# A change to a kernel

A Trainium2 kernel in raw Bass. Each change is traced through the code before it is run; then its result is given, and at the end why.

## The inputs

From the reference program:

~~~python
D_MODEL = 1024
BATCH = 1
SEQ = 512
DEPTH = 2
DEC_BATCH = 8
DEC_SEQ = 4
PAST_LEN = 2048
PAGE_SIZE = 128
H_A = 4
DK_A = 64
DV_A = 128
GATE_RANK = 16
GATE_TAU = 16.0
CHUNK = 64
H_B = 8
P_B = 64
N_B = 64
G_B = 2
CONV_W = 4
D_B = H_B * P_B
CONV_DIM = D_B + 2 * G_B * N_B
POOL_WINDOWS = (2, 4, 8, 16)
POOL_GROUP = 128
D_C = len(POOL_WINDOWS) * POOL_GROUP
POOL_BUF = max(POOL_WINDOWS) - 1
H_D = 8
HD_D = 64
D_D = H_D * HD_D
MOBA_BLOCK = 256
MOBA_TOPK = 3
MOBA_QBLOCK = 32
ROT_DIM = HD_D // 4
ROPE_THETA = 500000.0
N_GROUPS = 4
EXP_PER_GROUP = 8
TOP_FINE = 2
D_EXPERT = 256
D_AB_OUT = H_A * DV_A + D_B
D_CD_OUT = D_C + D_D
DN_ALPHA = (2 * DEPTH) ** 0.25
DN_BETA = (8 * DEPTH) ** -0.25
LN_EPS = 1e-5
RMS_EPS = 1e-6
kernel_name = 'hybrid_gla_ssd_pool_moba_hmoe_step'
~~~

The reference program's inputs, by name, type and shape:

~~~text
x_prompt: float32 [1, 512, 1024]
x_sample: float32 [8, 4, 1024]
state_gla: float32 [8, 4, 64, 128]
state_ssm: float32 [8, 8, 64, 64]
state_conv: float32 [8, 3, 768]
state_pool: float32 [8, 15, 512]
cache_k: float32 [160, 128, 8, 64]
cache_v: float32 [160, 128, 8, 64]
page_table: int32 [8, 16]
ab_w_in: float32 [1024, 2840]
ab_w_gate2: float32 [16, 256]
ab_b_gate: float32 [256]
ab_gla_norm: float32 [128]
ab_conv_w: float32 [4, 768]
ab_conv_b: float32 [768]
ab_dt_bias: float32 [8]
ab_a_log: float32 [8]
ab_d_skip: float32 [8]
ab_ssm_norm: float32 [512]
ab_w_out: float32 [1024, 1024]
cd_w_in: float32 [1024, 2048]
cd_w_pool: float32 [4, 128, 128]
cd_pool_scale: float32 [512]
cd_w_out: float32 [1024, 1024]
moe_w_coarse: float32 [2, 1024, 4]
moe_b_coarse: float32 [2, 4]
moe_w_fine: float32 [2, 4, 1024, 8]
moe_b_fine: float32 [2, 4, 8]
moe_w_gate_up: float32 [2, 4, 8, 1024, 512]
moe_w_down: float32 [2, 4, 8, 256, 1024]
ln_g: float32 [2, 2, 1024]
ln_b: float32 [2, 2, 1024]
~~~

## The kernel

This version passes the check below. Parts that the changes do not touch are left out, as marked.

~~~python
from contextlib import ExitStack
import numpy as np
import concourse.bass as bass
from concourse import mybir
F32 = mybir.dt.float32
I32 = mybir.dt.int32
ALU = mybir.AluOpType
ACT = mybir.ActivationFunctionType
AX = mybir.AxisListType
D = 1024
KD = D // 128
SEQ, NB, NS = 512, 8, 4
NTOK = SEQ + NB * NS
TILES = [(t, 128) for t in range(4)] + [(4, NB * NS)]
ORDER = TILES[4:] + TILES[:4]
ALPHA = 4 ** 0.25
LN_EPS, RMS_EPS = 1e-5, 1e-6
HALVED_EPS = LN_EPS * 4 / ALPHA ** 2
# ... lines 19 to 22 left out
NE, SLOT, DE = 32, 64, 256
NPAIR = (NE + (2 * NTOK - NE) // SLOT + 1) // 2
NTILE = 2 * NPAIR
ROWS = 640
FAR = 8192.0
# ... lines 28 to 35 left out
def constants():
# ... lines 37 to 61 left out
    parts["first"] = np.broadcast_to(places()[None, 0:64] + 1, (128, 64))
    parts["m128"] = np.broadcast_to(128 * np.arange(NPAIR + 1)[None, :], (128, NPAIR + 1))
    tok = p[:, None] + 128 * np.arange(5)
    parts["valid"] = tok < NTOK
    dest = np.concatenate([tok, tok + ROWS], axis=1)
    parts["dest"] = np.where(np.tile(tok < NTOK, 2), dest - FAR, 0)
# ... lines 68 to 91 left out
    def add(self, ins):
        ins.then_inc(self.sem, 1)
        self.n += 1
    def wait(self):
        self.eng.wait_ge(self.sem, self.n)
    def step(self, ins):
        self.add(ins)
        self.wait()
class Scope(ExitStack):
# ... lines 101 to 108 left out
    def sem(self, name):
        if f"{self.name}_{name}" in self.kept:
            return self.kept[f"{self.name}_{name}"]
        sem = self.enter_context(self.nc.semaphore(f"{self.name}_{name}"))
# ... lines 113 to 141 left out
def load_rows(sp, y, y_dram, y_in, tiles):
    for t, P in tiles:
        for k in range(2):
            row = ROWS * k + tok0(t)
# ... lines 146 to 151 left out
def final_stage(nc, name, C, X, xT, y_dram, E, out):
    with Scope(nc, name) as s:
# ... lines 154 to 189 left out
        def _(dve):
# ... lines 191 to 205 left out
            def centre(i):
# ... lines 207 to 209 left out
                c.step(V.scalar_tensor_tensor(out=X[:P, t, :], in0=y[t][:P, 0, :], scalar=mv[:P, t, 0:1], in1=g[:P, :],
                                              op0=ALU.subtract, op1=ALU.mult))
# ... lines 212 to 268 left out
def mixer_ab(nc, A, C, consts, X, xT, pages, kpages, row, wide, back, ahead):
    HALF = NTOK // 2
    with Scope(nc, "ab") as s:
        w = [x[:, :].rearrange("p (k n) -> p k n", k=KD) for x in wide] + [s.sb("w2", [128, KD, 512])]
        I = MixerInputs(A, s)
# ... lines 274 to 802 left out
        def _(pool):
            def of_sequences(first, n, width):
                return C("bmask")[0:32, first:first + n].unsqueeze(2).to_broadcast([32, n, width])
# ... lines 806 to 818 left out
        def _(dve):
# ... lines 820 to 996 left out
            for t, P in TILES:
# ... lines 998 to 1000 left out
                V.scalar_tensor_tensor(out=logit[:P, t, 0:256], in0=p[:P, 0:256], scalar=-1.0, in1=I.bg[:P, 0:256],
                                       op0=ALU.mult, op1=ALU.subtract).then_inc(by_dve, 1)
# ... lines 1003 to 1040 left out
            c.step(V.tensor_scalar(prow[:, :], prow[:, :], float(PAGE), C("pidx"), ALU.mult, ALU.add))
# ... lines 1042 to 1100 left out
            for h in range(2):
                dve.wait_ge(projected, h + 1)
                for q in range(4):
                    x = X[0:32, 4, 512 * h + 128 * q:512 * h + 128 * q + 128]
                    V.scalar_tensor_tensor(out=x, in0=x, scalar=ALPHA, in1=(pa, pb)[h][32 * q:32 * q + 32, 0:128],
                                           op0=ALU.mult, op1=ALU.add)
            turned(4)
def rank(V, c, dst, val, gt, eq, lt):
# ... lines 1109 to 1112 left out
    c.add(V.tensor_tensor(gt, m_val, n_val, ALU.is_gt))
# ... lines 1114 to 1117 left out
class Experts:
    RING = 7
    def __init__(self, nc, A, M, l, X, wide):
        self.tokof = M.sb("tokof", [128, NPAIR], I32)
        self.dest = M.sb("dest", [128, NPAIR], I32)
        self.share = M.sb("share", [128, NPAIR])
# ... lines 1124 to 1147 left out
               .then_inc(self.up_in[h][n // 2 % 4], 16)
    def load_down(self, eng, n):
        row = (self.l * NE + n) * 128
        eng.dma_start(self.wd[n % self.RING][:, :], self.w_dn[row:row + 128, :]).then_inc(self.down_in[n // 2 % 4], 16)
    def reload_up(self, eng, p, half_used, multiplied):
        for h, used in enumerate((half_used, multiplied)):
            eng.wait_ge(used, p + 1)
            for n in self.after(p):
                self.load_up(eng, n, (h,))
    def reload_down(self, eng, p, projected):
        eng.wait_ge(projected, p + 1)
        for n in self.after(p):
            self.load_down(eng, n)
    def load_down_part(self, eng, n, half, landed):
        row = (self.l * NE + n) * 128
        cols = slice(512 * half, 512 * half + 512)
        eng.dma_start(self.wd[n % self.RING][:, :].rearrange("p (j d) -> p j d", j=2)[:, :, cols],
                      self.w_dn[row:row + 128, :].rearrange("p (j d) -> p j d", j=2)[:, :, cols]).then_inc(landed, 16)
    def fill(self, eng):
        for i in range(2):
            for h in range(2):
                for a in range(2):
                    self.load_up(eng, 2 * i + a, (h,))
            for a in range(2):
                self.load_down(eng, 2 * i + a)
        self.load_up(eng, 4)
        self.load_down(eng, 4)
    def rows(self, pool, xd, i, landed):
        pool.indirect_dma_start(out=self.xg[i % 4][:, :], out_offset=None, in_=xd,
                                in_offset=bass.IndirectOffsetOnAxis(ap=self.tokof[:, i:i + 1], axis=0),
                                bounds_check=NTOK - 1, oob_is_err=False).then_inc(landed, 16)
def settle_parts(nc, s, place, C, X, lng, lnb, ln_T, mixT, w_dram, l, w_router, b_router, lg, xT, rows, E, back, done, ahead, first, old=None):
    gb = E.wd[5][:, 0:2 * D].rearrange("p (a n) -> p a n", a=2)
    w = E.w_out
    st, mv = place("st", [128, 5, 2, 6]), place("mv", [128, 5, 2])
    rstd, nmr, eps = place("rstd", [128, 5]), place("nmr", [128, 5]), place("eps", [128, 1])
    wr, br = place("wr", [128, KD, 36]), place("br", [128, 36])
    gbT, wrg, wrb = place("gbT", [128, 2, KD]), place("wrg", [128, KD, 36]), place("wrb", [128, 72])
    csum, cbias, shift = place("csum", [128, 36]), place("cbias", [128, 36]), place("shift", [128, 36])
    gt8, eq8 = place("gt8", [128, 8, 8]), place("eq8", [128, 8, 8])
    r4, r8 = place("r4", [128, 4]), place("r8", [128, 8])
    mx4, mx8, v2, lead = (place(x, [128, 1]) for x in ("mx4", "mx8", "v2", "lead"))
    sel, sel4, pick = place("sel", [128, 8]), place("sel4", [128, 8, 4]), place("pick", [128, 8])
    dif, ssum, pgrp = place("dif", [128, 5, 5]), place("ssum", [128, 5]), place("pg", [128, 5])
    As, A12 = place("As", [128, 2, 5, 32]), place("A12", [128, 5, 32])
    own, own2 = place("own", [128, 2, 32]), place("own2", [128, 2, 32])
    rsel, bsel = place("rsel", [128, 2, 5]), place("bsel", [128, 2, 5])
    hi, base, asel, pos = (place(x, [128, 10]) for x in ("hi", "base", "asel", "pos"))
    cmpT, tilesT = place("cmpT", [32, 8]), place("tilesT", [32, 1])
    away, ex, rr = place("away", [128, 32]), place("ex", [128, NTILE - NE]), place("rr", [128, 2, 10])
    to = place("to", [128, 2, NPAIR])
    gate = place("gate", [128, 2, 5])
# ... lines 1200 to 1206 stand in the diff
    pp = ahead
    def half_bank(i, h):
        if i == 0:
            return pp[2][:, 128 * h:128 * h + 128] if old else pp[h][:, 0:128]
        return pp[(2 * i + h - 2 if old else 2 * i + h) % 3][:, :]
    pt = [s.ps(f"t{i}") for i in range(2)]
    pm, pr = [s.ps(f"m{i}") for i in range(2)], s.ps("r")
    (gb_in, router_in, summed, added, dv, var_in, root, mean_in, normed, final, T_in, T_out, logits, logit_c,
     assigned, ranked, counted, positioned, placed, tiled, ex_in, ex_out, onehots, destined, shared, toks, told, blank, stored, scaled, prepared, prepared_c) = (s.sem(x) for x in (
         "gb_in", "router_in", "summed", "added", "dve_steps", "var_in", "root", "mean_in", "normed", "final",
         "T_in", "T_out", "logits", "logits_copied", "assigned", "ranked", "counted", "positioned", "placed", "tiled",
         "exp_in", "exp_out", "onehots", "destined", "shared", "toks", "told", "blank", "rows_stored", "router_scaled",
         "router_prepared", "prepared_copied"))
    w_in = [s.sem(f"w_in{h}") for h in range(2)]
    x_in = [s.sem(f"x_in{i}") for i in range(5)]
    hot, tables, picked, rows_out = (s.sem(x) for x in ("hot", "tables", "picked", "rows_out"))
    xt, x0, sl, hr = first.turned, first.x0, first.sl, first.hr
    def sync(sp):
        def router():
            sp.dma_start(wr[:, :, :], w_router[l]).then_inc(router_in, 16)
            sp.dma_start(gbT[:, :, :], ln_T).then_inc(router_in, 16)
            sp.dma_start(br[:, :], b_router[l].partition_broadcast(128)).then_inc(router_in, 16)
        router()
        if back:
            for t, P in ORDER:
                sp.dma_start(X[:P, t, :], back(t)).then_inc(x_in[t], 16)
        sp.dma_start(gb[:, 0, :], lng.partition_broadcast(128)).then_inc(gb_in, 16)
        sp.dma_start(gb[:, 1, :], lnb.partition_broadcast(128)).then_inc(gb_in, 16)
        E.fill(sp)
        for i, (t, P) in enumerate(ORDER):
            if i == 4:
                sp.wait_ge(summed, 10)
                E.load_up(sp, 5)
                E.load_up(sp, 6)
            sp.wait_ge(final, 2 * i + 2)
            sp.dma_start(rows[tok0(t):tok0(t) + P, :], X[:P, t, :]).then_inc(stored, 16)
        E.load_down(sp, 5)
        sp.wait_ge(stored, 16 * 5)
        sp.wait_ge(picked, 2)
        E.load_down(sp, 6)
    def gpsimd(pool):
        nc.gpsimd.memset(E.xg[1][:, :], 0.0).then_inc(blank, 1)
        pool.wait_ge(told, 1)
        pool.wait_ge(stored, 16 * 5)
        pool.wait_ge(xt, 1)
        E.rows(pool, rows, 1, s.kept[f"e{l}_rows1"])
        pool.wait_ge(tables, 1)
    def tensor(pe):
        def project(i, h, ks):
            t, P = ORDER[i]
            if 2 * i + h < done:
                return
# ... lines 1259 to 1270 left out
        def prepare():
            pe.wait_ge(scaled, 1)
            last = nc.tensor.matmul(pm[0][:, 0:72], C("ones"), wrb[:, :], start=True, stop=True)
# ... lines 1274 to 1283 left out
        def score(i, h):
# ... lines 1285 to 1290 left out
            for k in range(4 * h, 4 * h + 4):
                last = nc.tensor.matmul(pm[i % 2][:P, 0:36], xT[:, k, tok0(t):tok0(t) + P],
# ... lines 1293 to 1295 left out
        def count(i):
# ... lines 1297 to 1300 left out
            last = nc.tensor.matmul(pr[:, 32 * i:32 * i + 32], C("before"), mine,
                                    start=(i == 0), stop=(i == 4), skip_group_check=True)
            for j in range(i + 1, 5):
                last = nc.tensor.matmul(pr[:, 32 * j:32 * j + 32], C("ones"), mine, start=False, stop=False,
                                        skip_group_check=True)
            last.then_inc(ranked, 1)
        def totals():
            pe.wait_ge(logit_c, 4)
            pe.wait_ge(assigned, 5)
            for i in range(5):
                last = nc.tensor.matmul(pm[1][0:32, 0:8], A12[:, i, :], C("ones")[:, 0:8], start=(i == 0), stop=(i == 4))
# ... lines 1312 to 1318 left out
                if i == 4:
                    last.then_inc(picked, 1)
        full, front, second = range(KD), range(KD // 2), range(KD // 2, KD)
        if old:
            project(0, 0, full)
            project(0, 1, full)
            project(1, 0, second)
            prepare()
            project(1, 1, second)
        else:
            project(1, 1, front)
        flip(0, 0)
        flip(0, 1)
        if old:
            project(2, 0, front)
        else:
            project(1, 1, second[:2])
            prepare()
            project(1, 1, second[2:])
        score(0, 0)
        score(0, 1)
        for i in range(2, 5):
            if not old or i > 2:
                project(i, 0, front)
            flip(i - 1, 0)
            flip(i - 1, 1)
            project(i, 0, second)
            score(i - 1, 0)
            score(i - 1, 1)
            project(i, 1, front)
            count(i - 2)
            if i < 4:
                project(i, 1, second)
        flip(4, 0)
        project(4, 1, second[:2])
        score(4, 0)
        project(4, 1, second[2:])
        pe.wait_ge(added, 8)
        pick(0, (1,) if old else (0,))
        flip(4, 1)
        count(3)
        score(4, 1)
        pick(0, (0,) if old else (1,))
        pick(1)
        count(4)
        totals()
        pick(2)
        pick(3)
        pick(4)
        pe.wait_ge(tiled, 1)
        nc.tensor.matmul(pm[0][:, 0:32], tilesT[:, 0:1].to_broadcast([32, 128]), C("before")[0:32, 0:32],
                         start=True, stop=True)
        nc.tensor.matmul(pm[0][:, 32:64], tilesT[:, 0:1].to_broadcast([32, 128]), C("tri_p")[0:32, 0:32],
# ... lines 1372 to 1389 stand in the diff
        def add(i, h):
            t, P = ORDER[i]
            x = X[:P, t, 512 * h:512 * h + 512]
            if i == 0 and not old:
                V.bn_stats(st[:P, t, h, :], x).then_inc(added, 1)
                return
            if h == 0:
                dve.wait_ge(x_in[t], 16)
            dve.wait_ge(summed, 2 if old and i == 0 else 2 * i + h + 1)
            sums = [(half_bank(i, h)[:P, :], x)]
            if t == 4:
                sums = [(half_bank(0, h)[32 * q:32 * q + 32, :], x[:, 128 * q:128 * q + 128]) for q in range(4)]
            for f, part in sums:
                if old:
                    last = V.tensor_tensor(part, part, f, ALU.add)
                else:
                    last = V.scalar_tensor_tensor(out=part, in0=part, scalar=ALPHA, in1=f, op0=ALU.mult, op1=ALU.add)
            last.then_inc(added, 1)
            dve.wait_ge(added, 2 * i + h + 1)
            c.add(V.bn_stats(st[:P, t, h, :], x))
        def prepare_out():
            dve.wait_ge(prepared, 1)
            c.add(V.tensor_copy(csum[:, :], pm[0][:, 0:36]))
            V.tensor_tensor(cbias[:, :], pm[0][:, 36:72], br[:, :], ALU.add).then_inc(prepared_c, 1)
        def spread_begin(i):
            t, P = ORDER[i]
            c.wait()
            if i == 0 and not old:
                dve.wait_ge(added, 2)
            V.bn_aggr(mv[:P, t, :], st[:P, t, :, :].rearrange("p a b -> p (a b)")).then_inc(var_in, 1)
        def spread_end(i):
            t, P = ORDER[i]
            dve.wait_ge(root, i + 1)
            c.step(V.reciprocal(rstd[:P, t:t + 1], rstd[:P, t:t + 1]))
            V.tensor_scalar(nmr[:P, t:t + 1], mv[:P, t, 0:1], rstd[:P, t:t + 1], -1.0, ALU.mult, ALU.mult)\
             .then_inc(mean_in, 1)
        def shift_of(i):
            t, P = ORDER[i]
            c.wait()
            dve.wait_ge(mean_in, i + 1)
            if i == 0:
                dve.wait_ge(prepared_c, 1)
            else:
                dve.wait_ge(logit_c, i)
            c.step(V.scalar_tensor_tensor(out=shift[:P, :], in0=csum[:P, :], scalar=nmr[:P, t:t + 1], in1=cbias[:P, :],
                                          op0=ALU.mult, op1=ALU.add))
        def affine(i, halves=(0, 1)):
            t, P = ORDER[i]
            if i == 0:
                dve.wait_ge(gb_in, 32)
            for h in halves:
                x = X[:P, t, 512 * h:512 * h + 512]
                dve.wait_ge(normed, 2 * i + h + 1)
                c.step(V.tensor_tensor(x, x, gb[:P, 0, 512 * h:512 * h + 512], ALU.mult))
                V.tensor_tensor(x, x, gb[:P, 1, 512 * h:512 * h + 512], ALU.add).then_inc(final, 1)
        def choose(i):
            t, P = ORDER[i]
            dve.wait_ge(logits, i + 1)
            V.scalar_tensor_tensor(out=lg[:P, t, :], in0=pm[i % 2][:P, 0:36], scalar=rstd[:P, t:t + 1], in1=shift[:P, :],
# ... lines 1449 to 1462 left out
            for k in range(2):
                c.add(V.scalar_tensor_tensor(out=As[:P, k, t, :].rearrange("p (g e) -> p g e", g=4), in0=by_rank, scalar=float(k),
                                             in1=group, op0=ALU.is_equal, op1=ALU.mult))
        def leave(i):
# ... lines 1467 to 1470 left out
            c.add(V.tensor_tensor(dif[:P, t, 0:4], lc, mx4[:P, :].to_broadcast([P, 4]), ALU.subtract))
            c.step(V.tensor_reduce(v2[:P, :], pick[:P, :], AX.X, ALU.add))
            c.step(V.tensor_tensor(dif[:P, t, 4:5], v2[:P, :], mx8[:P, :], ALU.subtract))
# ... lines 1474 to 1479 left out
        def position(i):
# ... lines 1481 to 1485 left out
            c.step(V.tensor_tensor(own2[:, :, :], As[:, :, t, :],
                                   pr[:, 32 * i:32 * i + 32].unsqueeze(1).to_broadcast([128, 2, 32]), ALU.mult))
            c.add(V.tensor_reduce(rsel[:, :, t], own2[:, :, :], AX.X, ALU.add))
            V.scalar_tensor_tensor(out=slots[:, i, :], in0=pr[:, 32 * i:32 * i + 2], scalar=1.0, in1=A12[:, i, 0:2],
                                   op0=ALU.add, op1=ALU.mult).then_inc(positioned, 1)
        def heat(i):
# ... lines 1492 to 1494 left out
            V.tensor_tensor(G[:, i, :].rearrange("p (e n) -> p e n", e=2), slots[:, i, :].unsqueeze(2).to_broadcast([128, 2, 64]),
                            C("first").unsqueeze(1).to_broadcast([128, 2, 64]), ALU.is_equal).then_inc(hot, 1)
# ... lines 1497 to 1511 left out
        if not old:
            blanks()
        spread_begin(0)
        if not old:
            router_tables()
        add(1, 0)
        spread_end(0)
        prepare_out()
        add(1, 1)
        shift_of(0)
        for i in range(1, 5):
            affine(i - 1)
            if i > 1:
                add(i, 0)
            choose(i - 1)
            leave(i - 1)
            start_of(i - 1)
            if i >= 2:
                position(i - 2)
            if i == 4:
                for n in range(3):
                    heat(n)
            if i > 1:
                add(i, 1)
            spread_begin(i)
            if i == 4:
                position(3)
            spread_end(i)
            shift_of(i)
        choose(4)
        heat(3)
        affine(4, (0,))
        position(4)
        heat(4)
        affine(4, (1,))
        c.wait()
        start_of(4)
        dve.wait_ge(counted, 1)
        c.step(V.tensor_tensor(cmpT[:, :], pm[1][0:32, 0:8], C("m64")[0:32, :], ALU.is_gt))
        V.tensor_reduce(tilesT[:, :], cmpT[:, :], AX.X, ALU.add).then_inc(tiled, 1)
        dve.wait_ge(positioned, 5)
        r10, b10 = rsel[:, :, :].rearrange("p k t -> p (k t)"), bsel[:, :, :].rearrange("p k t -> p (k t)")
        c.add(V.tensor_scalar(hi[:, :], r10, SLOT - 0.5, None, ALU.is_gt))
        c.step(V.tensor_tensor(base[:, :], r10, b10, ALU.add))
        c.step(V.tensor_tensor(pos[:, :], hi[:, :], b10, ALU.mult))
        c.step(V.tensor_tensor(base[:, :], base[:, :], pos[:, :], ALU.subtract))
        dve.wait_ge(placed, 1)
        c.step(V.tensor_scalar(away[:, :], pm[0][:, 0:32], float(SLOT), float(SLOT * (NE - 1)), ALU.mult, ALU.add))
        c.step(V.tensor_tensor(far, As[:, :, :, :].rearrange("p k t e -> p (k t) e").rearrange("p (k a) e -> p k a e", a=2),
                               away[:, :].unsqueeze(1).unsqueeze(1).to_broadcast([128, 5, 2, 32]), ALU.mult))
        c.step(V.tensor_reduce(asel[:, :].rearrange("p (k a) -> p k a", a=2), far, AX.X, ALU.add))
        c.step(V.tensor_tensor(asel[:, :], asel[:, :], hi[:, :], ALU.mult))
        c.step(V.tensor_tensor(pos[:, :], asel[:, :], base[:, :], ALU.add))
# ... lines 1565 to 1586 stand in the diff
        c.step(V.tensor_tensor(ssum[:, :], ssum[:, :], pgrp[:, :], ALU.mult))
# ... lines 1588 to 1597 stand in the diff
                               C("tile").rearrange("p (k a) -> p k a", a=8).unsqueeze(3).to_broadcast([128, 2, 8, 32]), ALU.is_le))
        c.step(V.tensor_reduce(ex[:, :].rearrange("p (k a) -> p k a", a=8), big, AX.X, ALU.add))
        c.step(V.tensor_scalar(ex[:, :], ex[:, :], NE - 1.0, 128.0, ALU.min, ALU.mult))
        c.step(V.tensor_scalar(rr[:, 0, 0:2], ex[:, 0:2], C("pidx"), float(l * NE * 128), ALU.add, ALU.add))
        for h in range(2):
# ... lines 1603 to 1609 stand in the diff
        for i, (t, P) in enumerate(ORDER):
            for h in range(2):
                act.wait_ge(T_in, 2 * i + h + 1)
                nc.scalar.activation(xT[:, 4 * h:4 * h + 4, tok0(t):tok0(t) + P],
                                     pt[h][:, :4 * P].rearrange("p (c n) -> p c n", c=4), ACT.Copy).then_inc(T_out, 1)
            act.wait_ge(var_in, i + 1)
            nc.scalar.activation(rstd[:P, t:t + 1], mv[:P, t, 1:2], ACT.Sqrt, bias=eps[:P, :]).then_inc(root, 1)
            act.wait_ge(mean_in, i + 1)
            for h in range(2):
                x = X[:P, t, 512 * h:512 * h + 512]
                nc.scalar.activation(x, x, ACT.Identity, bias=nmr[:P, t:t + 1], scale=rstd[:P, t:t + 1])\
                  .then_inc(normed, 1)
        for h in range(2):
            act.wait_ge(picked, h + 1)
            nc.scalar.activation(E.xg[0][:, 512 * h:512 * h + 512], pp[1 + h][:, :], ACT.Copy).then_inc(rows_out, 1)
        act.wait_ge(xt, 1)
        for h in range(2):
            nc.scalar.activation(xT[:, 4 * h:4 * h + 4, 0:128], pt[h][:, :].rearrange("p (c n) -> p c n", c=4), ACT.Copy)\
              .then_inc(x0, 1)
# ... lines 1629 to 1635 stand in the diff
    by_arrival = range(2, main - 2)
    by_column_halves = E.l == 0
    parts = ((main, main + 1), (main + 1, NPAIR))
    wg, wd = E.wg, E.wd
    xg = E.xg
    xgT = [xT[:, :, 128 * i:128 * i + 128] for i in range(2)]
    sg, hh, hT = xT[:, 0, 256:256 + DE], xT[:, 1, 256:256 + DE], xT[:, 2:4, 256:384]
    pg, ph = first.pg, first.ph
    wx = [s.sem(f"extra_weights{i}") for i in range(2)]
    wxd = [s.sem(f"extra_down{i}") for i in range(2)]
    wx_second, down_second = s.sem("extra_second_half"), s.sem("last_down_second_half")
    xl = [s.sem(f"rows{i}") for i in range(4)]
    ys = [s.sem(f"kept{i}") for i in range(2)]
    all_landed = s.sem("all_landed")
    xt, gh, gu, sl, hr = first.turned, first.gh, first.gu, first.sl, first.hr
    xta, xtd, ht, htc, dh, dn, yc = (s.sem(x) for x in ("x_act", "x_dve", "h_T", "h_copied", "down_half", "down", "y_copied"))
    def tiles_of(eng):
        return eng.value_load(E.extra[0:1, 0:1], min_val=0, max_val=NTILE - NE)
    def gpsimd(pool):
        def rows(i):
            if i >= 4:
                pool.wait_ge(yc, i - 3)
            E.rows(pool, xd, i, xl[i % 4])
        def weights(i):
            before = (main - 2 - E.l, main - 1)[i - main] if i < main + 2 else i - 2
            pool.wait_ge(gu, before + 1)
            pool.wait_ge(dn, before + 1)
            if i == main:
                pool.wait_ge(E.up_in[1][(main - 1) % 4], 32 * ((main - 1) // 4 + 1))
            if i == main:
                for h, got in enumerate((wx[0], wx_second)):
                    for a in range(2):
                        nc.gpsimd.indirect_dma_start(out=wg[E.slot(i, a)][:, 2048 * h:2048 * h + 2048], out_offset=None, in_=E.w_halves,
                                                     in_offset=bass.IndirectOffsetOnAxis(ap=E.half_at[:, h, a:a + 1], axis=0))\
                            .then_inc(got, 16)
            for dst, src, got in ((wg, E.w_gu, wx), (wd, E.w_dn, wxd))[i == main:]:
                for a in range(2):
                    at = 2 * (i - main) + a
                    nc.gpsimd.indirect_dma_start(out=dst[E.slot(i, a)][:, :], out_offset=None, in_=src,
                                                 in_offset=bass.IndirectOffsetOnAxis(ap=E.widx[:, at:at + 1], axis=0))\
                        .then_inc(got[i % 2], 16)
        def scatter(i):
            pool.wait_ge(yc, i + 1)
            nc.gpsimd.indirect_dma_start(out=yd, in_=Y[i % 2][:, :], in_offset=None,
                                         out_offset=bass.IndirectOffsetOnAxis(ap=E.dest[:, i:i + 1], axis=0),
                                         bounds_check=2 * ROWS - 1, oob_is_err=False).then_inc(ys[i % 2], 16)
        def landed(n):
            for i in range(2):
                pool.wait_ge(ys[i], 16 * ((n - i + 1) // 2))
        rows(2)
        rows(3)
        tiles = tiles_of(pool)
        for i in range(main - 3):
# ... lines 1689 to 1701 left out
        with pool.If(tiles > 2):
# ... lines 1703 to 1705 left out
            for i in range(main + 1, NPAIR):
                if i + 2 < NPAIR:
# ... lines 1708 to 1710 left out
            landed(NPAIR)
        pool.sem_inc(all_landed, 1)
    def sync(sp):
        last = (NE - 1 - E.RING) // 2
# ... lines 1715 to 1738 left out
    def tensor(pe):
        def x_T(i):
            pe.wait_ge(xl[i % 4], 16 * (i // 4 + (i % 4 > 0)))
            if i == 1:
                pe.wait_ge(first.x0, 2)
# ... lines 1744 to 1750 left out
        def gate_up(i, h):
            if i < main:
                pe.wait_ge(E.up_in[h][i % 4], 32 * (i // 4 + 1))
            elif h == 0:
                pe.wait_ge(wx[i % 2], 32 * ((i - main) // 2 + 1))
            elif i == main:
                pe.wait_ge(wx_second, 32)
            if h == 0:
                pe.wait_ge(xta, i)
                pe.wait_ge(xtd, i)
                if i >= 2:
                    pe.wait_ge(hr, i - 1)
            for j in range(4 * h, 4 * h + 4):
                for a in range(2):
                    last = nc.tensor.matmul(pg[i % 2][64 * a:64 * a + 64, :], xgT[i % 2][:, j, 64 * a:64 * a + 64],
                                            wg[E.slot(i, a)][:, j * 512:(j + 1) * 512],
                                            start=(j == 0), stop=(j == KD - 1))
            last.then_inc((gh, gu)[h], 1)
        def h_T(i):
            pe.wait_ge(hr, i + 1)
            if i >= 1:
                pe.wait_ge(htc, i)
            hv = hh.rearrange("r (p j) -> r j p", j=2)
            for j in range(2):
                last = nc.tensor.transpose(ph[:, j * 128:(j + 1) * 128], hv[:, j, :], C("ident"))
            last.then_inc(ht, 1)
        def down(i):
            if i < main:
                pe.wait_ge(E.down_in[i % 4], 32 * (i // 4 + 1))
            else:
                pe.wait_ge(wxd[i % 2], 32 * ((i - main) // 2 + 1))
            pe.wait_ge(htc, i + 1)
            if i >= 1:
                pe.wait_ge(yc, i)
            for n2 in range(2):
                if by_column_halves and i == main - 1 and n2 == 1:
                    pe.wait_ge(down_second, 32)
                for j in range(2):
                    for a in range(2):
                        last = nc.tensor.matmul(py[n2][64 * a:64 * a + 64, :], hT[:, j, 64 * a:64 * a + 64],
                                                wd[E.slot(i, a)][:, j * D + n2 * 512:j * D + (n2 + 1) * 512],
                                                start=(j == 0), stop=(j == 1))
                last.then_inc((dh, dn)[n2], 1)
        def run(lo, hi):
            behind = 1 if lo == 2 else lo
            if lo > 2:
                x_T(lo)
            for i in range(lo, hi + 1):
                if i < hi:
                    gate_up(i, 0)
                if i > behind and i - 1 not in by_arrival:
                    h_T(i - 1)
                if i + 1 < hi:
                    x_T(i + 1)
                if i > behind and i - 1 not in by_arrival and i != main - 1:
                    down(i - 1)
                if i < hi:
                    gate_up(i, 1)
                if i == main - 1:
                    down(i - 1)
                if i in by_arrival:
# ... lines 1812 to 1819 stand in the diff
        run(2, main)
        tiles = tiles_of(pe)
        for (lo, hi), least in zip(parts, (0, 2)):
            with pe.If(tiles > least):
                run(lo, hi)
    def copy_x(i, half, eng, sem):
        eng.wait_ge(xt, i + 1)
        if i >= 2:
            eng.wait_ge(gu, i - 1)
        dst, src = xgT[i % 2][:, 4 * half:4 * half + 4, :], px[half][:, :].rearrange("p (j n) -> p j n", j=4)
        ins = nc.scalar.activation(dst, src, ACT.Copy) if half == 0 else nc.vector.tensor_copy(dst, src)
        ins.then_inc(sem, 1)
    def copy_y(i, dve):
        if i >= 2:
            dve.wait_ge(ys[i % 2], 16 * (i // 2))
        for half, done in enumerate((dh, dn)):
            dve.wait_ge(done, i + 1)
            part = slice(512 * half, 512 * half + 512)
            last = nc.vector.scalar_tensor_tensor(out=Y[i % 2][:, part], in0=py[half][:, :], scalar=E.share[:, i:i + 1],
                                                  in1=xg[i % 4][:, part], op0=ALU.mult, op1=ALU.add)
        last.then_inc(yc, 1)
    def scalar(act):
        def copy_h(i):
            act.wait_ge(ht, i + 1)
            if i >= 1:
                act.wait_ge(dn, i)
            nc.scalar.activation(hT, ph[:, 0:256].rearrange("p (j n) -> p j n", j=2), ACT.Copy).then_inc(htc, 1)
        def silu(i):
            act.wait_ge(gu, i + 1)
            act.wait_ge(hr, i)
            nc.scalar.activation(sg, pg[i % 2][:, 0:DE], ACT.Silu).then_inc(sl, 1)
        def run(lo, hi):
            if lo > 2:
                    copy_x(lo, 0, act, xta)
            behind = 1 if lo == 2 else lo
            for i in range(lo, hi + 1):
                if i > behind and i - 1 not in by_arrival:
                    copy_h(i - 1)
                if i + 1 < hi:
                    copy_x(i + 1, 0, act, xta)
                if i < hi:
                    silu(i)
                if i in by_arrival:
                    copy_h(i)
        copy_h(0)
        copy_x(1, 0, act, xta)
        copy_x(2, 0, act, xta)
        silu(1)
        run(2, main)
        tiles = tiles_of(act)
        for (lo, hi), least in zip(parts, (0, 2)):
            with act.If(tiles > least):
                run(lo, hi)
    def vector(dve):
        def hidden(i):
            dve.wait_ge(sl, i + 1)
            dve.wait_ge(ht, i)
            nc.vector.tensor_tensor(hh, sg, pg[i % 2][:, DE:2 * DE], ALU.mult).then_inc(hr, 1)
        def run(lo, hi):
            if lo > 2:
                    copy_x(lo, 1, dve, xtd)
            behind = 1 if lo == 2 else lo
            for i in range(lo, hi + 1):
                if i + 1 < hi:
                    copy_x(i + 1, 1, dve, xtd)
                if i > behind and i - 1 not in by_arrival and i != main - 1:
                    copy_y(i - 1, dve)
                if i < hi:
# ... lines 1888 to 1895 stand in the diff
        tiles = tiles_of(dve)
        for (lo, hi), least in zip(parts, (0, 2)):
            with dve.If(tiles > least):
                run(lo, hi)
    return sync, gpsimd, tensor, vector, scalar
class FirstPair:
    def __init__(self, nc, se, C, E, xT, pg, ph):
        self.nc, self.C, self.E, self.xT, self.pg, self.ph = nc, C, E, xT, pg, ph
        self.turned, self.x0, self.gh, self.gu, self.sl, self.hr = (se.sem(x) for x in (
            "x_T", "x_first", "gate_up_half", "gate_up", "silu", "hidden"))
    def x_T(self, pe, rows_out, px):
        pe.wait_ge(rows_out, 2)
        xv = self.E.xg[0][:, :].rearrange("r (p j) -> r j p", j=KD)
        for j in range(KD):
            last = self.nc.tensor.transpose(px[j // 4][:, (j % 4) * 128:(j % 4) * 128 + 128], xv[:, j, :], self.C("ident"))
        last.then_inc(self.turned, 1)
    def gate_up(self, pe, h):
        pe.wait_ge(self.E.up_in[h][0], 32)
        pe.wait_ge(self.x0, h + 1)
        for j in range(4 * h, 4 * h + 4):
            for a in range(2):
                last = self.nc.tensor.matmul(self.pg[0][64 * a:64 * a + 64, :], self.xT[:, j, 64 * a:64 * a + 64],
                                             self.E.wg[a][:, j * 512:(j + 1) * 512], start=(j == 0), stop=(j == KD - 1))
        last.then_inc((self.gh, self.gu)[h], 1)
    def silu(self, act):
        act.wait_ge(self.gu, 1)
        self.nc.scalar.activation(self.xT[:, 0, 256:256 + DE], self.pg[0][:, 0:DE], ACT.Silu).then_inc(self.sl, 1)
    def hidden(self, dve):
        dve.wait_ge(self.sl, 1)
        self.nc.vector.tensor_tensor(self.xT[:, 1, 256:256 + DE], self.xT[:, 0, 256:256 + DE], self.pg[0][:, DE:2 * DE], ALU.mult)\
            .then_inc(self.hr, 1)
def settle_and_experts(nc, l, C, X, lng, lnb, ln_T, mixT, w_dram, w_router, b_router, lg, xT, xd, yd, E, back, done, ahead, old, y, y_in,
                       lines, line_in, query):
    with Scope(nc, f"n{l}0") as s, Scope(nc, f"e{l}") as se:
        room = se.sb("Y", [128, 2 * D])
        at = [0]
        def place(name, shape):
            n = int(np.prod(shape[1:]))
            v = room[0:shape[0], at[0]:at[0] + n]
            at[0] += n
            assert at[0] <= 2 * D
            if len(shape) == 3:
                return v.rearrange("p (a b) -> p a b", a=shape[1])
            if len(shape) == 4:
                return v.rearrange("p (a b c) -> p a b c", a=shape[1], b=shape[2])
            return v
        first = FirstPair(nc, se, C, E, xT, ahead[0:2], ahead[2])
        (sync1, pool1, pe1, dve1, act1), px, py, unread = settle_parts(nc, s, place, C, X, lng, lnb, ln_T, mixT, w_dram, l, w_router,
                                                               b_router, lg, xT, xd, E, back, done, ahead, first, old)
        sync2, pool2, pe2, dve2, act2 = expert_parts(nc, se, C, X, E, xT, xd, yd, first, px, py, unread,
                                                     [room[:, D * i:D * i + D] for i in range(2)], y, y_in, lines, line_in, query)
        block = s.block()
        @block.sync
# ... lines 1949 to 1999 left out
def mixer_cd(nc, A, C, X, xT, pages, kpages, table, wide, jb, y, y_dram, kept, old):
# ... lines 2001 to 2003 left out
    S = [flat[:, 2048 * G:2048 * G + 2048] for G in range(2)]
    Q = flat[:, 4096:5120].rearrange("p (b c n) -> p b c n", b=NB, c=4)
    with Scope(nc, "cd") as s:
# ... lines 2007 to 2603 left out
        def _(dve):
            c, V = Count(dve, dv), nc.vector
            lt8 = C("lt8").rearrange("p (n m) -> p n m", n=8)
            def rotate(x, t):
# ... lines 2608 to 2619 left out
                c.add(V.tensor_tensor(x1, r[0], r[1], ALU.subtract))
# ... lines 2621 to 2639 left out
            def soften(G):
                c.wait()
                rank(V, c, rk[:, :], gs[:, 8 * G:8 * G + 8], gt8[:, :, :], eq8[:, :, :], lt8)
                c.step(V.tensor_scalar(rk[:, :], rk[:, :], 2.5, NEG, ALU.is_gt, ALU.mult))
# ... lines 2644 to 2670 left out
            def window(g, between=None):
# ... lines 2672 to 2688 left out
                c.add(V.scalar_tensor_tensor(out=Df[:, g, PBUF:512], in0=p_[:, 2 * PBUF:], scalar=1.0 / win,
                                             in1=u[:, 2 * PBUF:], op0=ALU.mult, op1=ALU.subtract))
                c.add(V.scalar_tensor_tensor(out=Df[:, g, 512:544].rearrange("p (b s) -> p b s", s=NS),
                                             in0=s_[:, :, PBUF:], scalar=1.0 / win, in1=us[:, :, PBUF:],
                                             op0=ALU.mult, op1=ALU.subtract))
                c.wait()
                V.tensor_tensor(Df[:, g, 0:PBUF], Df[:, g, 0:PBUF], u[:, PBUF:2 * PBUF], ALU.subtract)\
# ... lines 2696 to 2744 left out
            def restore(i):
# ... lines 2746 to 2750 left out
                c.step(V.scalar_tensor_tensor(out=x, in0=x, scalar=ALPHA, in1=gamma[:P, :], op0=ALU.mult, op1=ALU.mult))
                V.scalar_tensor_tensor(out=x, in0=beta[:P, :], scalar=ALPHA, in1=x, op0=ALU.mult, op1=ALU.add)\
# ... lines 2753 to 2841 left out
def build(nc, A, cols, ncols):
    xd = nc.dram_tensor("token_rows", [NTOK, D], F32).ap()
    xs = nc.dram_tensor("kept_rows", [NTOK, D], F32).ap()
    yd = nc.dram_tensor("expert_rows", [2 * ROWS, D], F32).ap()
# ... lines 2846 to 2855 left out
        xT = S.sb("xT", [128, KD, NTOK])
        lg = S.sb("lg", [128, 5, 36])
        wide = [S.sb(f"wide{i}", [128, KD * 512]) for i in range(2)]
        def C(name):
            return consts[:, cols[name][0]:cols[name][1]]
# ... lines 2861 to 2951 left out
~~~

## The check

Each version is built for the chip and then run in the instruction-level simulator with its race detector on. The run must end, and the outputs must be finite and agree with the reference within bounds. A version can fail by a data race, a semaphore race, a deadlock, NaN or inf, wrong values, a read of memory that it has not written, or a refusal by the build. The simulator fills memory that was never written with NaN and refuses most reads of bytes that still belong to an earlier tile.

## Change 1, to the kernel above

~~~diff
--- before.py
+++ after.py
@@ -1200,7 +1200,7 @@
     slots = place("slots", [128, 5, 2])
     G = E.xg[1][:, 0:640].rearrange("p (t n) -> p t n", t=5)
     onehot = [xT[:, n, 128:256] for n in range(8)] + [xT[:, 2 + n, 384:512] for n in range(2)]
-    ci = [xT[:, 4 + n, 256:256 + 10 * NPAIR].rearrange("p (a n) -> p a n", a=10) for n in range(3)]
+    of_pair, share_of, dest_of = (xT[:, n, 256:256 + 10 * NPAIR].rearrange("p (a n) -> p a n", a=10) for n in (6, 4, 5))
     far = xT[:, 0:5, 128:192].rearrange("p k (a n) -> p k a n", a=2)
     ge = xT[:, 7, 256:256 + 10 * (NPAIR + 1)].rearrange("p (a n) -> p a n", a=10)
     big = xT[:, 6:8, 256:512].rearrange("p k (a n) -> p k a n", a=8)
@@ -1372,18 +1372,14 @@
                          start=True, stop=True).then_inc(placed, 1)
         first.x_T(pe, rows_out, pt)
         first.gate_up(pe, 0)
+        first.gate_up(pe, 1)
         pe.wait_ge(destined, 1)
+        pe.wait_ge(shared, 1)
+        pe.wait_ge(onehots, 2)
         for n in range(10):
-            if n in (0, 8):
-                pe.wait_ge(onehots, n // 8 + 1)
-            last = nc.tensor.matmul(pm[1][:, 0:NPAIR], onehot[n], ci[2][:, n, :], start=(n == 0), stop=(n == 9))
+            last = nc.tensor.matmul(pr[:, 0:2 * NPAIR], onehot[n], xT[:, 4:6, 256 + NPAIR * n:256 + NPAIR * n + NPAIR],
+                                    start=(n == 0), stop=(n == 9))
         last.then_inc(toks, 1)
-        first.gate_up(pe, 1)
-        pe.wait_ge(shared, 1)
-        for n in range(10):
-            last = nc.tensor.matmul(pr[:, 0:NPAIR], onehot[n], ci[1][:, n, :], start=(n == 0), stop=(n == 9))
-        last.then_inc(toks, 1)
-        pe.wait_ge(tables, 1)
     def vector(dve):
         c, V = Count(dve, dv), nc.vector
         lt8 = C("lt8").rearrange("p (n m) -> p n m", n=8)
@@ -1565,22 +1561,18 @@
         c.step(V.tensor_tensor(ge[:, :, :], pos[:, :].unsqueeze(2).to_broadcast([128, 10, NPAIR + 1]),
                                C("m128").unsqueeze(1).to_broadcast([128, 10, NPAIR + 1]), ALU.is_ge))
         c.add(V.tensor_reduce(rr[:, 0, :], ge[:, :, 1:NPAIR + 1], AX.X, ALU.add))
-        c.step(V.tensor_tensor(ci[0], ge[:, :, 0:NPAIR], ge[:, :, 1:NPAIR + 1], ALU.subtract))
+        c.step(V.tensor_tensor(of_pair, ge[:, :, 0:NPAIR], ge[:, :, 1:NPAIR + 1], ALU.subtract))
         c.add(V.scalar_tensor_tensor(out=rr[:, 1, :], in0=rr[:, 0, :], scalar=-128.0, in1=pos[:, :],
                                      op0=ALU.mult, op1=ALU.add))
         c.wait()
         V.tensor_tensor(xT[:, :, 128:256], rr[:, 1, 0:8].unsqueeze(2).to_broadcast([128, 8, 128]),
                         C("iota").unsqueeze(1).to_broadcast([128, 8, 128]), ALU.is_equal).then_inc(onehots, 1)
-        V.tensor_tensor(ci[2], ci[0], C("dest").unsqueeze(2).to_broadcast([128, 10, NPAIR]), ALU.mult).then_inc(destined, 1)
+        V.tensor_tensor(dest_of, of_pair, C("dest").unsqueeze(2).to_broadcast([128, 10, NPAIR]), ALU.mult).then_inc(destined, 1)
         V.tensor_tensor(xT[:, 2:4, 384:512], rr[:, 1, 8:10].unsqueeze(2).to_broadcast([128, 2, 128]),
                         C("iota").unsqueeze(1).to_broadcast([128, 2, 128]), ALU.is_equal).then_inc(onehots, 1)
         leave(4)
         c.step(V.tensor_copy(pick[0:1, 0:1], pick[0:1, 1:2]))
         V.tensor_copy(pick[0:1, 2:3], pick[0:1, 1:2]).then_inc(ex_in, 1)
-        dve.wait_ge(toks, 1)
-        c.step(V.tensor_scalar(to[:, 0, :], pm[1][:, 0:NPAIR], FAR, None, ALU.add))
-        c.step(V.tensor_scalar(to[:, 1, :], to[:, 0, :], ROWS - 0.5, -float(ROWS), ALU.is_gt, ALU.mult))
-        V.tensor_tensor(E.tokof[:, :], to[:, 0, :], to[:, 1, :], ALU.add).then_inc(told, 1)
         dve.wait_ge(ex_out, 1)
         c.step(V.tensor_reduce(ssum[:, :], dif[:, :, 0:4], AX.X, ALU.add))
         c.step(V.tensor_scalar(pgrp[:, :], dif[:, :, 4], 1.0, None, ALU.add))
@@ -1588,10 +1580,10 @@
         c.step(V.reciprocal(gate[:, 0, :], ssum[:, :]))
         c.step(V.tensor_tensor(gate[:, 0, :], gate[:, 0, :], C("valid"), ALU.mult))
         c.step(V.tensor_tensor(gate[:, 1, :], gate[:, 0, :], dif[:, :, 4], ALU.mult))
-        V.tensor_tensor(ci[1], ci[0],
+        V.tensor_tensor(share_of, of_pair,
                         gate[:, :, :].rearrange("p k t -> p (k t)").unsqueeze(2).to_broadcast([128, 10, NPAIR]),
                         ALU.mult).then_inc(shared, 1)
-        c.add(V.tensor_copy(E.dest[:, :], to[:, 0, :]))
+        dve.wait_ge(shared, 1)
         ends = pm[0][:, 32:64]
         c.add(V.tensor_copy(E.extra[:, :], ends[0:1, 31:32]))
         c.step(V.tensor_tensor(big, ends.unsqueeze(1).unsqueeze(1).to_broadcast([128, 2, 8, 32]),
@@ -1603,7 +1595,11 @@
             c.add(V.tensor_scalar(E.half_at[:, h, :], rr[:, 0, 0:2], 2.0, float(h), ALU.mult, ALU.add))
         c.step(V.tensor_scalar(E.widx[:, :], ex[:, :], C("pidx"), float(l * NE * 128), ALU.add, ALU.add))
         first.hidden(dve)
-        dve.wait_ge(toks, 2)
+        dve.wait_ge(toks, 1)
+        c.step(V.tensor_scalar(to[:, 0, :], pr[:, NPAIR:2 * NPAIR], FAR, None, ALU.add))
+        c.step(V.tensor_scalar(to[:, 1, :], to[:, 0, :], ROWS - 0.5, -float(ROWS), ALU.is_gt, ALU.mult))
+        V.tensor_tensor(E.tokof[:, :], to[:, 0, :], to[:, 1, :], ALU.add).then_inc(told, 1)
+        c.step(V.tensor_copy(E.dest[:, :], to[:, 0, :]))
         V.tensor_scalar(E.share[:, :], pr[:, 0:NPAIR], 2 / ALPHA, None, ALU.mult).then_inc(tables, 1)
         dve.wait_ge(tables, 1)
     def scalar(act):
@@ -1629,7 +1625,6 @@
         act.wait_ge(ex_in, 1)
         nc.scalar.activation(dif[:, :, :], dif[:, :, :], ACT.Exp).then_inc(ex_out, 1)
         first.silu(act)
-        act.wait_ge(tables, 1)
     return (sync, gpsimd, tensor, vector, scalar), pt, pm, pr
 def expert_parts(nc, s, C, X, E, xT, xd, yd, first, px, py, unread, Y, y, y_in, lines, line_in, query):
     main = NE // 2
@@ -1812,8 +1807,8 @@
                     h_T(i)
                     down(i)
         h_T(0)
+        down(0)
         x_T(1)
-        down(0)
         gate_up(1, 0)
         x_T(2)
         gate_up(1, 1)
@@ -1888,8 +1883,8 @@
                     hidden(i)
                 if i == main - 1 or i in by_arrival:
                     copy_y(i if i in by_arrival else i - 1, dve)
+        copy_y(0, dve)
         copy_x(1, 1, dve, xtd)
-        copy_y(0, dve)
         copy_x(2, 1, dve, xtd)
         hidden(1)
         run(2, main)
~~~

### Trace

1. The diff, hunk by hunk.
 - (a) `ci` becomes `of_pair`, `share_of`, `dest_of`: `xT` rows 6, 4, 5, columns from 256, 10·NPAIR wide.
 - (b) PE: `gate_up(pe, 1)` moves ahead of the table matmuls. Two groups of ten (`pm[1]`, `pr`) become one into `pr[:, 0:2 * NPAIR]`, with one `toks`. The wait on `tables` goes.
 - (c) DVE: the `told` block leaves its place after `ex_in`.
 - (d) DVE: `E.dest` moves; `dve.wait_ge(shared, 1)` comes in.
 - (e) DVE: `to`, `tokof`, `told`, `E.dest` follow `first.hidden`, read from `pr`.
 - (f) ACT loses its wait on `tables`.
 - (g) PE runs `down(0)` before `x_T(1)`.
 - (h) DVE runs `copy_y(0)` before `copy_x(1, 1)`.

2. Numbers. NTOK = 544 and NPAIR = (32 + 1056//64 + 1)//2 = 24. `xT` is [128, 8, 544]. Each table takes columns 256:496; `ge` is row 7, 256:506; `big` is rows 6:8, 256:512. main = 16.

3. Are indices still paired? `of_pair` viewed as (10, 24) places entry n at 256 + 24n. The matmul takes `xT[:, 4:6, 256 + NPAIR * n:256 + NPAIR * n + NPAIR]`: n=0 gives 256:280, n=5 gives 376:400, n=9 gives 472:496. Row 4 is share and row 5 is dest, so the product has share in columns 0:24 and dest in 24:48. The DVE reads `pr[:, NPAIR:2 * NPAIR]` as dest and `pr[:, 0:NPAIR]` as share. `onehot[n]` is unchanged and its order still matches.

4. Is the moving operand legal? It is [128, 2, 24] with partitions in dim 0, 48 elements against 48 output columns, well below 512 and in one bank. Later dims are element steps along a partition, as the Trainium skill's SBUF page describes, and row step 544 fits. The output is written as a flat [128, 48] while the input has two free dims. Element counts agree; whether the builder compares ranks is not printed, so this cannot count as a fault.

5. Does the group in `pr` destroy ranks still needed? `start=(n == 0)` clears the bank's bits and overwrites 48 columns. The readers of `pr` are `position(0..4)`. The DVE passed `dve.wait_ge(positioned, 5)`, and the other read into `own2` is stepped, well before `shared`, on which PE now waits. All ten matmuls write the same columns, so the accumulation is intact. The former occupant's last count has `stop=(i == 4)`.

6. Row 6 is now scratch of the DVE and is overwritten by `big`. Its readers are the `dest_of` and `share_of` multiplies. `dve.wait_ge(shared, 1)` follows the second, and DVE is strict FIFO, so the first is done as well. `big` also covers row 7, whose reads were stepped earlier. PE reads only rows 4 and 5 there, which `big` does not touch. Previously row 6 was read by PE, guarded by `toks`; that need has gone with the rows' swap.

7. Are the tables complete before PE reads? PE waits `destined` 1 (row 5), `shared` 1 (row 4), `onehots` 2 (both halves). `of_pair` is stepped before its multiplies. Scores that used `xT` columns 256 onward were finished by `choose(4)`, which waits `logits` 5.

8. Could the moved waits close a cycle? PE: `x_T`, `gate_up` 0 and 1 need `rows_out`, `x0`, `up_in`. ACT issues `x0` from `xt`, then waits `ex_in`, which the DVE gives after `leave(4)` with no wait on `toks`. ACT gives `ex_out`; the DVE gives `shared`, fills `ex`, then waits `sl`. ACT's silu waits `gu` 1, and PE gives that before its `shared` wait. DVE then waits `toks` 1, which PE gives after `shared`. Every edge points forward.

9. `told` is later: Pool waits `told`, `stored`, `xt`, loads row block 1, waits `tables`. DVE gives both `told` and `tables` before `copy_y(0)`. PE's `x_T(1)` waits `xl[1]` at 16·(0+1) = 16, the one transfer. No cycle: `down(0)` comes earlier and does not need those rows.

10. PE's lost wait on `tables` protected what? `h_T(0)` waits `hr` 1, the completion of `first.hidden`. `down(0)` writes `pm[0]` and `pm[1]`. The last `pm[0]` read, `ends`, is before hidden, and the stepped chain through `ex` and `widx` completes it. `pm[1]` was last read for `cmpT`; the later read by `to` has moved to `pr`. So no bank conflict arises while DVE may still read `pr` for `to` and `share`. `pr` itself is passed on as `unread`; any later uses are in left-out lines. PE's `x_T(1)` needs `told`, which follows the `to` read; `down(1)` waits `yc` 1, after `tables`.

11. ACT's lost wait: `copy_h(0)` waits `ht` 1 and writes rows 2:4, columns 256:384. `onehot[8:10]` are columns 384:512, disjoint. `copy_x(1, 0)` overwrites `onehot` columns 128:256, but waits `xt` 2; PE issues that transpose after the ten matmuls, and the skill's TensorE page gives MATMULs program-order completion. The same covers DVE's `copy_x(1, 1)`.

12. `E.extra` is read by `value_load` on PE and ACT. It is complete by the step on `big`, before `hr`; PE waits `hr`, ACT waits `ht` behind it.

13. `Y[0]` aliases the scratch in `room`, including `to` perhaps. Does `copy_y(0)` overwrite something unread? `to` is read by `tokof` and then by the stepped `E.dest`; waiting for the latter covers the former, and `dve.wait_ge(tables, 1)` stands before. ACT's last use, `dif`, ended at `ex_out`. PE's `tilesT` read ended at `placed`.

14. `copy_y(0)` needs `dh` 1 and `dn` 1 from `down(0)`; that needs `htc` 1 from ACT's `copy_h(0)`, first in its list, and `down_in[0]` 32. Neither needs `copy_x(1)`. Afterwards `gate_up(1, 0)` waits `xta` 1 and `xtd` 1, both reachable. Had (g) been left without (h) the orders would still agree; together they do too.

15. Pool's readers: `tokof` after `told`; `E.dest` is stepped before the instruction that raises `tables`; `widx` and `half_at` are older. `E.share` is read after the DVE's own wait on `tables`. `toks` now has one increment and one wait of 1.

16. Weighing: the riskiest new access is `down(0)` into `pm[0:2]` without the `tables` wait, closed by `pe.wait_ge(hr, i + 1)` and by moving the dest result to `pr`. What remains open is the rank of the moving operand and any hidden uses of `unread`. No printed line yields a failure, so the forecast is a pass.

Verdict before the run: it passes the check (chance of passing: 86 in 100).

### Result

The version passed the check.

## Why change 1 passed

A near version failed with a data race:

~~~text
PsumBankConflict: PSUM bank conflict (core 0): PE WRITE(n00_psum_m1) and the earlier DVE READ(n00_psum_m1) both use PSUM bank 6, partitions 0-31, and nothing orders them: the earlier instruction is DVE instruction #561 and engine PE is only synchronized with DVE instructions through #560.
[cut]
~~~

From that version to this one:

~~~diff
--- before.py
+++ after.py
@@ -1378,5 +1378,5 @@
         pe.wait_ge(onehots, 2)
         for n in range(10):
-            last = nc.tensor.matmul(pm[1][:, 0:2 * NPAIR], onehot[n], xT[:, 4:6, 256 + NPAIR * n:256 + NPAIR * n + NPAIR],
+            last = nc.tensor.matmul(pr[:, 0:2 * NPAIR], onehot[n], xT[:, 4:6, 256 + NPAIR * n:256 + NPAIR * n + NPAIR],
                                     start=(n == 0), stop=(n == 9))
         last.then_inc(toks, 1)
@@ -1597,9 +1597,9 @@
         first.hidden(dve)
         dve.wait_ge(toks, 1)
-        c.step(V.tensor_scalar(to[:, 0, :], pm[1][:, NPAIR:2 * NPAIR], FAR, None, ALU.add))
+        c.step(V.tensor_scalar(to[:, 0, :], pr[:, NPAIR:2 * NPAIR], FAR, None, ALU.add))
         c.step(V.tensor_scalar(to[:, 1, :], to[:, 0, :], ROWS - 0.5, -float(ROWS), ALU.is_gt, ALU.mult))
         V.tensor_tensor(E.tokof[:, :], to[:, 0, :], to[:, 1, :], ALU.add).then_inc(told, 1)
         c.step(V.tensor_copy(E.dest[:, :], to[:, 0, :]))
-        V.tensor_scalar(E.share[:, :], pm[1][:, 0:NPAIR], 2 / ALPHA, None, ALU.mult).then_inc(tables, 1)
+        V.tensor_scalar(E.share[:, :], pr[:, 0:NPAIR], 2 / ALPHA, None, ALU.mult).then_inc(tables, 1)
         dve.wait_ge(tables, 1)
     def scalar(act):
~~~

The change removes PE's `pe.wait_ge(tables, 1)` and moves `down(0)` ahead of `x_T(1)`. `down(0)` writes `py`, which is `pm`, and before that PE's last wait on the DVE is `pe.wait_ge(hr, i + 1)`, directly and through `htc`. `hr` is raised by `first.hidden(dve)`, and the reads of the table result come after it: into `to`, then into `E.share`. So that result must not stand in a bank that `down(0)` writes. The line that keeps this is `nc.tensor.matmul(pr[:, 0:2 * NPAIR], ...`, with both reads also taken from `pr`.

The near version put the product and both reads in `pm[1]`. Its message names PE writing `n00_psum_m1` against DVE instruction #561, with PE synchronized through #560. Likely #560 is the multiply in `first.hidden` and #561 the first read into `to`, with `down(0)`'s second half as the writer; the message prints no source lines. The kernel before the change also read `pm[1]` into `to`, but it did so before `first.hidden(dve)`, and PE waited there for `tables` before `down(0)`.

The rule is in the message and in the skill's PSUM page: two engines on one bank and 32-partition quadrant must be ordered, at whatever address. No later use of `pr` as `unread` is printed.

On a chip. No chip run of this version is shown, and a pass in the simulator leaves that open.

The trace in hindsight. The forecast was right. Step 10 decided it: it asked what the lost `tables` wait protected, found that `hr` covers the last reads of `pm[0]` and of `pm[1]`, and saw that "the later read by `to` has moved to `pr`". The near version's message confirms that the same reads from `pm[1]` would be unordered. Recounted: NPAIR 24, tables in columns 256 to 496, dest in product columns 24 to 48, `xl[1]` at 16. The pass settles, for the build and the simulator, two open doubts: the operand with two free dims against a flat output (step 4) and any later uses of `unread` (steps 10 and 16), which rested on left-out lines. Step 14's remark on (g) without (h) was not run.

To carry over. When a cross-engine wait is removed and a matmul into reused PSUM moves earlier, list every read or write of those banks by another engine and check that the waits left are raised after the last of them; otherwise keep or add a wait, or put the result being read in another bank.
